# A change to a kernel

A Trainium2 kernel in raw Bass. Each change is traced through the code before it is run; then its result is given, and at the end why.

## The inputs

From the reference program:

~~~python
D_MODEL = 2048
BATCH = 1
SEQ = 256
DEPTH = 1
N_Q_HEADS = 16
N_KV_HEADS = 4
HEAD_DIM = 64
WINDOW = 128
ATTN_BLOCK = 128
N_BUCKETS = 32
MAX_DISTANCE = 128
GLA_HEADS = 4
GLA_DK = D_MODEL // 2 // GLA_HEADS
GLA_DV = D_MODEL // GLA_HEADS
GLA_LOWRANK = 16
GLA_NORMALIZER = 16.0
GLA_CHUNK = 64
D_FF = 5632
CONV_WIDTH = 3
EPS = 1e-6
NEG_INF = -1e30
ATTN_Q_W = N_Q_HEADS * HEAD_DIM
ATTN_KV_W = N_KV_HEADS * HEAD_DIM
GLA_K_W = GLA_HEADS * GLA_DK
GLA_V_W = GLA_HEADS * GLA_DV
IN_SPLITS = (ATTN_Q_W, ATTN_KV_W, ATTN_KV_W, GLA_K_W, GLA_K_W, GLA_V_W, GLA_V_W, GLA_LOWRANK, D_MODEL, D_MODEL)
D_IN = sum(IN_SPLITS)
kernel_name = "hybrid_swa_sink_gla_convffn_adaln"
_drawn_inputs = setup_inputs
def setup_inputs(seed: int = 0) -> dict:
    key = jax.random.key(seed)
    ks = jax.random.split(key, 24)
    f32 = jnp.float32
    L, D = DEPTH, D_MODEL
    def nrm(k, shape, scale):
        return jax.random.normal(k, shape, f32) * scale
    return {
        "x": nrm(ks[0], (BATCH, SEQ, D), 1.0),
        "c": nrm(ks[1], (BATCH, D), 1.0),
        "rel_bias_table": nrm(ks[2], (N_BUCKETS, N_Q_HEADS), 0.5),
        "w_ada": nrm(ks[3], (L, D, 6 * D), D ** -0.5),
        "b_ada": nrm(ks[4], (L, 6 * D), 0.02),
        "norm1_gain": 1.0 + nrm(ks[5], (L, D), 0.02),
        "w_in": nrm(ks[6], (L, D, D_IN), D ** -0.5),
        "q_norm_gain": 1.0 + nrm(ks[7], (L, HEAD_DIM), 0.02),
        "k_norm_gain": 1.0 + nrm(ks[8], (L, HEAD_DIM), 0.02),
        "attn_sinks": nrm(ks[9], (L, N_Q_HEADS), 0.5),
        "w_gk_up": nrm(ks[10], (L, GLA_LOWRANK, GLA_K_W), GLA_LOWRANK ** -0.5),
        "b_gk": nrm(ks[11], (L, GLA_K_W), 0.02),
        "gla_norm_gain": 1.0 + nrm(ks[12], (L, GLA_DV), 0.02),
        "w_branch_attn": nrm(ks[13], (L, ATTN_Q_W, D), ATTN_Q_W ** -0.5),
        "w_branch_gla": nrm(ks[14], (L, GLA_V_W, D), GLA_V_W ** -0.5),
        "w_out": nrm(ks[15], (L, D, D), D ** -0.5),
        "norm2_gain": 1.0 + nrm(ks[16], (L, D), 0.02),
        "w_ffn_up": nrm(ks[17], (L, D, 2 * D_FF), D ** -0.5),
        "ffn_conv_w": nrm(ks[18], (L, CONV_WIDTH, 2 * D_FF), CONV_WIDTH ** -0.5),
        "ffn_conv_b": nrm(ks[19], (L, 2 * D_FF), 0.02),
        "w_ffn_down": nrm(ks[20], (L, D_FF, D), D_FF ** -0.5),
    }
def setup_inputs(seed=0):
    import zlib
    import numpy as np
    out = dict(_drawn_inputs(seed))
    spreads = {}
    factors = {'norm1_gain': 5.208,
     'q_norm_gain': 8.0,
     'k_norm_gain': 8.0,
     'attn_sinks': 200.0,
     'b_gk': 8.0,
     'gla_norm_gain': 8.0,
     'norm2_gain': 14.109,
     'ffn_conv_b': 16.573,
     'rel_bias_table': 5.2}
    for name, (base, spread) in spreads.items():
        noise = np.random.default_rng([zlib.crc32(name.encode()), seed]).standard_normal(out[name].shape)
        drawn = base * np.exp(spread * noise) if base else spread * noise
        out[name] = __import__('jax').numpy.asarray(drawn.astype(out[name].dtype))
    for name, factor in factors.items():
        out[name] = (out[name] * factor).astype(out[name].dtype)
    return out
~~~

## The kernel

This version passes the check below. Parts that the changes do not touch are left out, as marked.

~~~python
from contextlib import ExitStack
import numpy as np
import concourse.bass as bass
from concourse import mybir
F32 = mybir.dt.float32
F32R = mybir.dt.float32r
ALU = mybir.AluOpType
ACT = mybir.ActivationFunctionType
AX = mybir.AxisListType
ds = bass.ds
P = 128
D = 2048
T = 256
KT = D // P
NB = 512
NT = NB // P
HQ, HKV, DH = 16, 4, 64
NBUCKETS, MAXDIST = 32, 128
GH, DK, DV, LR, CH = 4, 256, 512, 16, 64
FF = 5632
FT = FF // P
D_IN = 11792
EPS = 1e-6
MASKED = -1e30
C_AQ, C_AKV, C_GQ, C_GV, C_GR, C_GLR = 0, 1024, 1536, 3584, 5632, 7680
C_GA, C_GB = 7696, 9744
SLOTS = 4
AHEAD = 4
ADA_SLOTS = 4
ADA_W = 1024
ADA_COLS = ADA_W // P
U_GA3 = 24
U_QKV = 32
U_GQK = 56
U_GV = 88
U_GR = 120
U_MERGE = 152
MERGE_UNITS = 8 + 4 + 8
U_WOUT = U_MERGE + 4 * MERGE_UNITS
U_UP = U_WOUT + 32
UP_STEPS = FF // NB
U_DOWN = U_UP + 16 * UP_STEPS
DOWN_UNITS = FT // 2
UNITS = U_DOWN + 4 * DOWN_UNITS
QK_STEPS = ((55, 56, 52), (56, 58, 54), (58, 60, 56))
EARLY = 8
PE_PARTS = ((1, 3), (5, 7), (5, 7), (5, 7), (5, 7), (7,), (7,), (7,))
DVE_PARTS = tuple(tuple(p for p in range(EARLY) if p not in mine) for mine in PE_PARTS)
COLS_BEFORE = tuple(2 * sum(len(p) for p in DVE_PARTS[:q]) for q in range(9))
E_GATE1, E_GATE2 = 4, 8
MOD_TILE = (None, None, 48, 56, 32, 40, 64, 72, 80, 88)
WOUT_EXTRA = ((1, 2, 1, 2), (1, 1, 1, 2), (1, 1, 1, 2), ())
GATE2_FIRST = 12
def one_hot_distances():
    dist = P - 1 - np.arange(P)
    half = NBUCKETS // 2
    large = half + (np.log(np.maximum(dist, 1) / half) / np.log(MAXDIST / half) * (NBUCKETS - half)).astype(np.int64)
    bucket = np.where(dist < half, dist, np.minimum(large, NBUCKETS - 1))
    return (np.arange(NBUCKETS)[:, None] == bucket[None, :]).astype(np.float32)
def merged_free(n):
    return 8 + n // 2 + n % 2
def gate2_tile(d):
    if GATE2_FIRST <= d < GATE2_FIRST + KT:
        return d - GATE2_FIRST
    if GATE2_FIRST + KT < d <= GATE2_FIRST + 2 * KT:
        return d - GATE2_FIRST - 1
def second_unit_of(n):
    return (n // 3, n % 3) if n < 18 else (6 + n % 2, (n - 18) // 2)
class Run:
    def __init__(self, base, i=None, per=0):
        self.base, self.i, self.per = base, i, per
    def at(self, k=0):
        return self.base + k if self.i is None else self.i * self.per + (self.base + k)
    def slot(self, k):
        return (self.base + k) % SLOTS
    def landed(self, k):
        n = 16 * ((self.base + k) // SLOTS + 1)
        return n if self.i is None else self.i * (16 * self.per // SLOTS) + n
class Own:
    def __init__(self, eng, sem):
        self.eng, self.sem, self.n, self.i, self.per = eng, sem, 0, None, 0
    def __call__(self, instruction):
        instruction.then_inc(self.sem, 1)
        self.n += 1
        self.eng.wait_ge(self.sem, self.n if self.i is None else self.i * self.per + self.n)
    def note(self, instruction):
        instruction.then_inc(self.sem, 1)
        self.n += 1
    def enter(self, i, per):
        self.i, self.per, self.start = i, per, self.n
    def leave(self, turns):
        assert self.n - self.start == self.per, (self.n - self.start, self.per)
        self.n, self.i = self.start + turns * self.per, None
def layer(nc, x, c, rel, w_ada, b_ada, g1, w_in, qg, kg, sinks, wgk, bgk, ggla, wba, wbg, wo, g2,
          w_up, conv_w, conv_b, w_dn, onehot, out):
    rel_dram = nc.dram_tensor("bias_by_distance", (HQ, P + 1, P), F32, kind="Internal").ap()
    ga_dram = nc.dram_tensor("ga_before_shift", (4, P, 2, NB), F32, kind="Internal").ap()
# ... lines 98 to 107 left out
    KB = 1024
    base = 16512
    def sb(name, at, shape, dt=F32):
        return nc.alloc_sbuf_tensor_at(name, shape, dt, offset=base + int(at * KB))
# ... lines 112 to 189 left out
    acc_dn = sb("acc_dn", 192, [P, ADA_W])
    ident = sb("ident", 204, [P, P])
    ones = sb("ones", 204.5, [P, P])
    vec = sb("vec", 205, [P, 5, P])
    def small(name, row, col, shape):
        return sb(name, 205 + (row * P + col) * 4 / KB, shape)
# ... lines 196 to 204 left out
    snkrow = sb("snkrow", 131.25, [1, HQ])
    halves = sb("halves", 130.5, [P, P])
    keep = sb("keep", 133, [P, T])
    at = sb("at", 115, [P, 384])
    psum = nc.alloc_psum_tensor("ps", [P, 8, NB], F32)
    ps = psum[:, 0:4].rearrange("p (b c) (j t) -> p b (c j) t", b=2, t=T)
    b4 = psum[:, 4]
    b56 = psum[:, 5:7].rearrange("p c (j t) -> p (c j) t", t=T)
    b7 = psum[:, 7]
    ps_tok = psum[:, 0:4].rearrange("p (b a) n -> p b a n", b=2)
    b56_tok = psum[:, 5:7]
    modp = b4[:, 0:ADA_COLS]
    rs_b = psum[:, 0, 0:T]
    hi_b4 = b4[:, T:2 * T]
    V_BADA = vec[:, 0, 0:96]
    V_G1 = vec[:, 0, 96:112]
    V_C = vec[:, 0, 112:128]
    V_G2 = vec[:, 1, 88:104]
    V_BGK = vec[:, 1, 104:112]
    V_GG = vec[:, 1, 112:116]
    V_QG = vec[:, 1, 116:117]
    V_KG = vec[:, 1, 117:118]
    with ExitStack() as ctx:
        def sem(name):
            return ctx.enter_context(nc.semaphore(name))
# ... lines 230 to 242 left out
        xsq_done, n1_root, n1_rstd, xs_done = sem("xsq_done"), sem("n1_root"), sem("n1_rstd"), sem("xs_done")
        x_tr, xnT_ready = sem("x_tr"), sem("xnT_ready")
        early_full = [sem(f"early_full{i}") for i in range(EARLY)]
        col_done, col_pe, col_sum, col_taken = sem("col_done"), sem("col_pe"), sem("col_sum"), sem("col_taken")
# ... lines 247 to 279 left out
        def rows(dram, n):
            return dram.rearrange("(r f) -> r f", f=n)
        @block.sync
        def _(sp):
            def load(u, k, src):
                if u.base + k >= SLOTS:
                    sp.wait_ge(lo_done, u.at(k - SLOTS + 1))
                sp.dma_start(stage[:, u.slot(k)], src).then_inc(stage_full[u.slot(k)], 16)
            def load_rows(a, k, src, kt, col, to=ada):
                if a.base + k >= ADA_SLOTS:
                    sp.wait_ge(ada_done, a.at(k - ADA_SLOTS + 1))
                col = slice(col, col + ADA_W)
                rows = src[:, kt, col] if isinstance(kt, int) else src[:, ds(kt, 1), col].rearrange("p k n -> p (k n)")
                sp.dma_start(to[:, a.slot(k)], rows).then_inc(ada_full[a.slot(k)], 16)
            def load_mod(e, k, to=ada):
                load_rows(Run(KT * e), k, ada_k, k, MOD_TILE[e] * P, to)
# ... lines 296 to 315 left out
            def save_ga(b):
                sp.wait_ge(ga_out, b + 1)
                sp.dma_start(ga_dram[b], ga_sb[:, b]).then_inc(ga_saved, 16)
            def store(b, t):
                sp.wait_ge(outs_ready, 2 * b + t + 1)
                sp.dma_start(out_t[:, t, b * NB:(b + 1) * NB], outs[:, b, t]).then_inc(stored, 16)
            def gate_bias(dst, tile):
                return sp.dma_start(dst, b_ada[:, tile * P:tile * P + D].broadcast_to([P, D]))
# ... lines 324 to 413 left out
        def _(pool):
            own = Own(pool, pool_own)
            own(pool.memset(ident[:], 1.0))
            own(pool.affine_select(out=ident[:], in_=ident[:], compare_op=ALU.is_equal, fill=0.0, base=0,
                                   pattern=[[-1, P]], channel_multiplier=1))
            own(pool.memset(ones[:], 1.0))
            own(pool.memset(halves[:], 0.0))
            own(pool.memset(halves[0:DH, 0:DH], 1.0))
            own(pool.memset(halves[DH:P, DH:P], 1.0))
            pool.memset(eps[:], EPS).then_inc(consts, 1)
            pool.wait_ge(consts, 1)
            pool.wait_ge(bias_in, 16)
            pool.affine_select(out=bias[:, :, P:2 * P], in_=bias[:, :, P:2 * P], compare_op=ALU.is_ge, fill=MASKED,
                               base=0, pattern=[[0, HQ], [-1, P]], channel_multiplier=1).then_inc(bias_ready, 1)
            pool.wait_ge(bias_ready, 1)
            pool.affine_select(out=bias[:, :, 0:P], in_=bias[:, :, 0:P], compare_op=ALU.is_gt, fill=MASKED,
                               base=0, pattern=[[0, HQ], [1, P]], channel_multiplier=-1).then_inc(bias_ready, 1)
            pool.wait_ge(bias_ready, 2)
            pool.wait_ge(z_sb, 8)
            own(pool.memset(keep[:], 1.0))
            pool.memset(keep[:].rearrange("p (c t) -> p c t", t=CH)[:, :, 0:1], 0.0).then_inc(keep_ready, 1)
            pool.wait_ge(keep_ready, 1)
            pool.wait_ge(pv_done, 4)
            pool.wait_ge(p_ready, 4)
            pool.wait_ge(ps_free[0], 6)
            pool.wait_ge(ps_free[1], 5)
            pool.memset(at[:], 0.0).then_inc(at_zero, 1)
            pool.wait_ge(at_zero, 1)
            for h in range(GH):
                if h:
                    pool.wait_ge(o_ps, h)
                    pool.wait_ge(at_ready, 2 * h)
                pool.tensor_copy(gvh[:].rearrange("p a n -> p (a n)"),
                                 gv[:, h].rearrange("p a n -> p (a n)")).then_inc(gvh_ready, 1)
                pool.wait_ge(gvh_ready, h + 1)
                pool.wait_ge(at_sb, h + 1)
                pool.affine_select(out=at[:, 0:T], in_=at[:, 0:T], compare_op=ALU.is_ge, fill=0.0, base=0,
                                   pattern=[[1, T]], channel_multiplier=-1).then_inc(at_ready, 1)
                pool.wait_ge(at_ready, 2 * h + 1)
                pool.affine_select(out=at[:, T:T + P], in_=at[:, T:T + P], compare_op=ALU.is_ge, fill=0.0, base=0,
                                   pattern=[[1, P]], channel_multiplier=-1).then_inc(at_ready, 1)
                pool.wait_ge(osq_done, h + 1)
                own(pool.tensor_tensor(osq[:, 0:2], osq[:, 0:2], osq[:, 2:4], ALU.add))
                pool.tensor_tensor(osq[:, 0], osq[:, 0], osq[:, 1], ALU.add).then_inc(osq_sum, 1)
        @block.scalar
        def _(act):
            own = Own(act, act_own)
            def hi(u, k):
                act.wait_ge(stage_full[u.slot(k)], u.landed(k))
                if u.base + k >= SLOTS:
                    act.wait_ge(used, u.at(k - SLOTS + 1))
                act.activation(w_hi[:, u.slot(k)], stage[:, u.slot(k)], ACT.Copy).then_inc(hi_done, 1)
            def rstd_of(dst, src, n):
                own(act.activation(dst, src, ACT.Ln, scale=1.0 / n, bias=eps[:, 0:1]))
                return act.activation(dst, dst, ACT.Exp, scale=-0.5)
# ... lines 469 to 481 left out
            def x_from(n):
                b7_pair = b7.rearrange("p (a t) -> p a t", a=2)
                dst, src = ((xnT[:, 0:4], ps[:, 0]), (xnT[:, 4:8], ps[:, 1]), (xnT[:, 8:12], b56),
                            (xnT[:, 12:14], b7_pair), (xnT[:, 14:16], b7_pair))[n]
                act.wait_ge(x_tr, n + 1)
                act.activation(dst, src, ACT.Copy).then_inc(xnT_ready, 1)
            u = Run(0)
            def xa_hi(pair):
                pairs, slot = slice(2 * pair, 2 * pair + 2), slice(2 * (pair % 2), 2 * (pair % 2) + 2)
                act.wait_ge(col_taken, pair // 2 + 1)
                act.wait_ge(xnT_ready, (1, 2, 3, 5)[pair // 2])
                if pair >= 2:
                    act.wait_ge(xa_ready, pair - 1)
# ... lines 495 to 510 left out
            def ga_away(b, out2, done):
                act.wait_ge(used, done)
                if b == 0:
                    act.wait_ge(x_tr, 5)
                act.activation(ga_sb[:, b], out2, ACT.Copy).then_inc(ga_out, 1)
# ... lines 516 to 531 left out
            def tables():
                act.dma_start(relt[:], rel).then_inc(misc_in, 16)
                act.dma_start(hot[:], onehot).then_inc(misc_in, 16)
                act.dma_start(snkrow[:], sinks).then_inc(misc_in, 16)
                act.dma_start(wgk_s[:], wgk[0]).then_inc(misc_in, 16)
# ... lines 537 to 608 left out
            def decays(h):
                act.activation(eg[:], lg[:, 2 * h:2 * h + 2], ACT.Exp, scale=1 / 16).then_inc(gla_exp, 1)
                act.activation(en[:], lg[:, 2 * h:2 * h + 2], ACT.Exp, scale=-1 / 16).then_inc(gla_exp, 1)
            def cross_decays(h):
                act.wait_ge(gla_arg, h + 1)
                act.activation(kx[:], kx[:], ACT.Exp, scale=1 / 16).then_inc(gla_exp, 1)
                act.activation(qx[:], qx[:], ACT.Exp, scale=1 / 16).then_inc(gla_exp, 1)
            def probs_out(g):
                act.wait_ge(p_tr, g + 1)
                own(act.activation(pt[:, 0], b7, ACT.Copy))
                act.activation(pt[:, 1:3], b56, ACT.Copy).then_inc(pt_ready, 1)
            def attended_hi(g):
                act.wait_ge(pv_done, g + 1)
                act.activation(ya_hi[:, 2 * g:2 * g + 2].rearrange("p t (n q) -> p t n q", n=2),
                               b7.rearrange("p (n t q) -> p t n q", n=2, t=2), ACT.Copy).then_inc(yahi_done, 1)
            def exps(g, between):
                act.wait_ge(m_ready, g + 1)
                for t in range(NT):
                    own(act.activation(p0[:, t], p0[:, t], ACT.Exp, bias=nmx[:, 0, t:t + 1], accum_out=rsum[:, 0, t:t + 1]))
                hi(*between)
                for t in range(NT):
                    own(act.activation(p1[:, t], p1[:, t], ACT.Exp, bias=nmx[:, 1, t:t + 1], accum_out=rsum[:, 1, t:t + 1]))
                act.activation(esk[:], esk[:], ACT.Exp).then_inc(exped, 1)
# ... lines 632 to 703 left out
            def merged_hi(i):
                act.wait_ge(m_tr, i + 1)
                act.activation(m_hi[:, 4 * i:4 * i + 4], b56, ACT.Copy).then_inc(mhi_done, 1)
# ... lines 707 to 732 left out
            def x1_turned(b):
                act.wait_ge(x1_tr, b + 1)
                act.activation(x1T[:, 4 * b:4 * b + 4], ps[:, 1] if b == 3 else b56, ACT.Copy).then_inc(x1T_ready, 1)
# ... lines 736 to 761 left out
            with act.Fori(0, UP_STEPS) as i:
                for b, cv in enumerate((cva, cvb)):
                    u = Run(U_UP + 8 * b, i, 16)
                    act.wait_ge(used, u.at(8))
                    act.activation(up[:], psum[:, 4 * (1 - b):4 * (2 - b), T:2 * T], ACT.Copy).then_inc(lo_half, 1)
                    for k in range(8):
                        hi(u, 8 + AHEAD + k)
# ... lines 769 to 786 left out
        def _(dve):
            own = Own(dve, dve_own)
            TT, TS, STT = dve.tensor_tensor, dve.tensor_scalar, dve.scalar_tensor_tensor
            def lo(u, k):
                dve.wait_ge(hi_done, u.at(k + 1))
                TT(w_lo[:, u.slot(k)], stage[:, u.slot(k)], w_hi[:, u.slot(k)].bitcast(F32), ALU.subtract).then_inc(lo_done, 1)
# ... lines 793 to 801 left out
            def take_mod(e):
                dve.wait_ge(mod_red, e + 1)
                m = slice(MOD_TILE[e], MOD_TILE[e] + ADA_COLS)
                TT(mod[:, m], modp, V_BADA[:, m], ALU.add).then_inc(mod_ready, 1)
            def take_ga_col(e):
                dve.wait_ge(mod_red, e + 1)
                dve.tensor_copy(ga_col[:, 8 * e:8 * e + 8], modp).then_inc(mod_ready, 1)
            def take_gate(e, dst, half, banks):
                dve.wait_ge(mod_red, e + 1)
                lo_cols, hi_cols = (slice(half * ADA_W + n * NB, half * ADA_W + (n + 1) * NB) for n in range(2))
                own(TT(dst[:, lo_cols], banks[0], dst[:, lo_cols], ALU.add))
                TT(dst[:, hi_cols], banks[1], dst[:, hi_cols], ALU.add).then_inc(mod_ready, 1)
# ... lines 814 to 832 left out
            def take_scale(q):
                tiles = slice(4 * q, 4 * q + 4)
                dve.wait_ge(col_sum, q + 1)
                own(TT(a1[:, tiles], b4[:, 0:4], V_G1[:, tiles], ALU.mult))
                TT(a1[:, tiles], a1[:, tiles], b1[:, tiles], ALU.add).then_inc(col_taken, 1)
            def take_shift(q):
                tiles = slice(4 * q, 4 * q + 4)
                dve.wait_ge(col_sum, 4 + q + 1)
                TT(mod[:, tiles], b4[:, 0:4], V_BADA[:, tiles], ALU.add).then_inc(col_taken, 1)
            def low_half(pair, there, ready):
                pairs, slot = slice(2 * pair, 2 * pair + 2), slice(2 * (pair % 2), 2 * (pair % 2) + 2)
                dve.wait_ge(there, pair + 1)
                TT(h_lo[:, pairs], hr[:, slot], h_hi[:, pairs].bitcast(F32), ALU.subtract).then_inc(ready, 1)
            def xa_lo(pair):
                low_half(pair, xahi_done, xa_ready)
            def h_of(pair):
                low_half(pair, hhi_done, h_ready)
# ... lines 850 to 944 left out
            def attended_lo(g):
                dve.wait_ge(yahi_done, g + 1)
                TT(ya_lo[:, 2 * g:2 * g + 2].rearrange("p t (n q) -> p t n q", n=2),
                   b7.rearrange("p (n t q) -> p t n q", n=2, t=2),
                   ya_hi[:, 2 * g:2 * g + 2].rearrange("p t (n q) -> p t n q", n=2).bitcast(F32), ALU.subtract).then_inc(ya_ready, 1)
# ... lines 950 to 966 left out
            def soft_probs(g):
                dve.wait_ge(exped, g + 1)
                own(TT(rsum[:], rsum[:], esk[:], ALU.add))
                own(dve.reciprocal(rsum[:], rsum[:]))
                own(TT(p0[:], p0[:], rsum[:, 0].unsqueeze(2).broadcast_to([P, NT, P]), ALU.mult))
                TT(p1[:], p1[:], rsum[:, 1].unsqueeze(2).broadcast_to([P, NT, 2 * P]), ALU.mult).then_inc(p_ready, 1)
# ... lines 973 to 1046 left out
                lo(u, 10)
                dve.wait_ge(rsg_ready, n + 1)
                for j in range(NT):
                    f = STT(out=yt[:, j], in0=b56[:, j], scalar=V_GG[:, j:j + 1], in1=rsg[:], op0=ALU.mult, op1=ALU.mult)
                    own.note(f) if j < NT - 1 else own(f)
                lo(u, 11)
                dve.wait_ge(ps_free[par], 6 + n // 2 + n % 2)
                TT(yt[:], yt[:], sil[:], ALU.mult).then_inc(yt_ready, 1)
                if n == GH - 1:
                    lo(Run(U_MERGE), AHEAD)
                dve.wait_ge(yghi_done, n + 1)
                TT(yg_lo[:, 4 * n:4 * n + 4], yt[:], yg_hi[:, 4 * n:4 * n + 4].bitcast(F32), ALU.subtract).then_inc(yg_ready, 1)
            take_mod(2)
            def merged_lo(i):
                dve.wait_ge(mhi_done, i + 1)
                TT(m_lo[:, 4 * i:4 * i + 4], b56, m_hi[:, 4 * i:4 * i + 4].bitcast(F32), ALU.subtract).then_inc(m_done, 1)
            for i in range(4):
                a = Run(KT * (3 + i))
                first = U_MERGE + i * MERGE_UNITS
                n = 3 * i
                if i:
                    dve.wait_ge(mrg_ready, i)
                for j in range(NT):
                    f = TS(diag[:, j * P:(j + 1) * P], ident[:], ga_col[:, NT * i + j:NT * i + j + 1], None, ALU.mult)
                f.then_inc(diag_ready, 1)
                for k in range(AHEAD, 8 + AHEAD):
                    if i or k > AHEAD:
                        lo(Run(first), k)
                    times_c(a, k - 4, k - 4, first=k == 4)
                    if i and k == AHEAD + 3:
                        merged_lo(i - 1)
                    if k == AHEAD + 4:
                        dve.wait_ge(ga_row, i + 1)
                        dve.wait_ge(ga_in, 16 * (i + 1))
                        TT(sig_a[:], sig_a[:], b4.unsqueeze(1).broadcast_to([P, 2, NB]), ALU.add).then_inc(ga_added, 1)
                for k in range(AHEAD, 4 + AHEAD - 1):
                    lo(Run(first + 8), k)
                    times_c(a, 4 + k, 4 + k)
                dve.wait_ge(used, first + 12)
                dve.wait_ge(siga_done, i + 1)
                TT(mrg[:], ps_tok[:, n % 2], sig_a[:], ALU.mult).then_inc(ps_free[n % 2], 1)
                lo(Run(first + 8), 4 + AHEAD - 1)
                times_c(a, 4 + 4 + AHEAD - 1, 4 + 4 + AHEAD - 1)
                for k in range(AHEAD, 8 + AHEAD - 1):
                    lo(Run(first + 12), k)
                    if k < 8:
                        times_c(a, 8 + k, 8 + k)
                dve.wait_ge(used, first + 20)
                dve.wait_ge(ps_free[(1 + n) % 2], merged_free(n))
                TT(mrg2[:], ps_tok[:, (1 + n) % 2], sig_b[:], ALU.mult).then_inc(ps_free[(1 + n) % 2], 1)
                dve.wait_ge(ps_free[n % 2], merged_free(n + 1))
                dve.wait_ge(ps_free[(1 + n) % 2], merged_free(n + 2))
                TT(mrg[:], mrg[:], mrg2[:], ALU.add).then_inc(mrg_ready, 1)
                lo(Run(first + 12), 8 + AHEAD - 1)
                if i in (0, 3):
                    take_mod(3 + i)
                else:
                    dve.wait_ge(gate1_in, 16)
                    take_gate(3 + i, gate1, i - 1, (b4, b7))
            a = Run(KT * 7)
            kt = 0
            for b in range(4):
                par = (1 + b) % 2
                cols = slice(b * NB, (b + 1) * NB)
                u = Run(U_WOUT + 8 * b)
                for k in range(AHEAD, 7 + AHEAD):
                    lo(u, k)
                    for _ in range(WOUT_EXTRA[b][k - 4] if k < 8 and WOUT_EXTRA[b] else 0):
                        times_c(a, kt, kt, first=kt == 0)
                        kt += 1
                    if b == 0 and k == AHEAD + 3:
                        merged_lo(3)
                    if b == 3 and k == AHEAD + 5:
                        take_mod(7)
                        dve.wait_ge(mod_ready, 8)
                        own(STT(out=a2[:], in0=mod[:, 4 * KT:5 * KT], scalar=1.0, in1=V_G2, op0=ALU.add, op1=ALU.mult))
                dve.wait_ge(x_back[b], 16)
                dve.wait_ge(mod_ready, 6)
                if b < 3:
                    dve.wait_ge(used, u.at(8))
                    TT(gated[:], ps_tok[:, par], gate1[:, cols].unsqueeze(1).broadcast_to([P, 2, NB]), ALU.mult).then_inc(ps_free[par], 1)
                    dve.wait_ge(ps_free[par], 14 + (b + 1) // 2)
                    TT(x1[:, :, cols], gated[:], x1[:, :, cols], ALU.add).then_inc(x1_done, 1)
                else:
                    dve.wait_ge(wout_half, 1)
                    own(TT(gated[:, 0], ps_tok[:, par, 0], gate1[:, cols], ALU.mult))
                    TT(x1[:, 0, cols], gated[:, 0], x1[:, 0, cols], ALU.add).then_inc(x1_half, 1)
                    dve.wait_ge(used, u.at(8))
                    TT(gated[:, 1], ps_tok[:, par, 1], gate1[:, cols], ALU.mult).then_inc(ps_free[par], 1)
                    dve.wait_ge(ps_free[par], 14 + (b + 1) // 2)
                    TT(x1[:, 1, cols], gated[:, 1], x1[:, 1, cols], ALU.add).then_inc(x1_done, 1)
                dve.wait_ge(x1_done, b + 1)
                if b < 3:
                    lo(u, 7 + AHEAD)
            dve.wait_ge(x1sq_done, 8)
            dve.tensor_reduce(rs2[:], ssq[:], AX.X, ALU.add).then_inc(n2_sum, 1)
            lo(Run(U_WOUT + 24), 7 + AHEAD)
            dve.wait_ge(n2_rstd, 1)
            own(dve.reciprocal(rs2[:], rs2[:]))
            for t in range(2):
                f = TS(diag2[:, t * P:(t + 1) * P], ident[:], rs2[:, t:t + 1], None, ALU.mult)
            f.then_inc(diag2_done, 1)
            def h2_f(pair):
                if pair >= 2:
                    dve.wait_ge(h2_ready, pair - 1)
                dve.wait_ge(x1T_ready, pair // 2 + 1)
                for j in range(2):
                    kt = 2 * pair + j
                    f = STT(out=xr[:, kt % 4], in0=x1T[:, kt], scalar=a2[:, kt:kt + 1], in1=rs_b, op0=ALU.mult, op1=ALU.mult)
                    own.note(f) if j == 0 else f.then_inc(h2f, 1)
            def h2_lo_of(pair):
                dve.wait_ge(h2f, pair + 1)
                dve.wait_ge(h2hi_done, pair + 1)
                for j in range(2):
                    kt = 2 * pair + j
                    f = STT(out=h2[:, kt, 1], in0=xr[:, kt % 4], scalar=mod[:, 3 * KT + kt:3 * KT + kt + 1],
                            in1=h2[:, kt, 0].bitcast(F32), op0=ALU.add, op1=ALU.subtract)
                    own.note(f) if j == 0 else f.then_inc(h2_ready, 1)
            dve.wait_ge(rs_row, 1)
            for pair in range(8):
                h2_f(pair)
                if pair:
                    h2_lo_of(pair - 1)
            h2_lo_of(7)
            for k in range(AHEAD, 8 + AHEAD):
                lo(Run(U_UP), k)
            with dve.Fori(0, UP_STEPS) as i:
                own.enter(i, 2 * 7)
                for b, cv in enumerate((cva, cvb)):
                    par = (1 + b) % 2
                    u = Run(U_UP + 8 * b, i, 16)
                    dve.wait_ge(lo_half, i * 2 + (b + 1))
                    TT(up[:], psum[:, 4 * (1 - b):4 * (2 - b), 0:T], up[:], ALU.add).then_inc(ps_free[par], 1)
                    for k in range(8):
                        lo(u, 8 + AHEAD + k)
                        if k < 2:
                            tiles = (2 * k, 2 * k + 1)
                            dve.wait_ge(cv0, i * 8 + (4 * b + 2 * k + 2))
                            for j in tiles:
                                f = STT(out=cv[:, j, 1:T], in0=up[:, j, 0:T - 1], scalar=vec[:, 3, ds(i * NT + (b * FT + j), 1)],
                                        in1=cv[:, j, 1:T], op0=ALU.mult, op1=ALU.add)
                                own.note(f) if j % 2 == 0 else own(f)
                            for j in tiles:
                                f = STT(out=cv[:, j, 2:T], in0=up[:, j, 0:T - 2], scalar=vec[:, 2, ds(i * NT + (b * FT + j), 1)],
                                        in1=cv[:, j, 2:T], op0=ALU.mult, op1=ALU.add)
                                f.then_inc(cv_done, 1) if j == NT - 1 else own.note(f)
                        if k == 3 and b == 1:
                            dve.wait_ge(cv_done, i * 2 + 2)
                            dve.wait_ge(sil_done, i + 1)
                            TT(cvb[:], cva[:], cvb[:], ALU.mult).then_inc(gf_done, 1)
                        if k == 5 and b == 1:
                            dve.wait_ge(ghi_done, i + 1)
                            TT(g_lo[:, ds(i * NT, NT)], cvb[:], g_hi[:, ds(i * NT, NT)].bitcast(F32), ALU.subtract).then_inc(g_ready, 1)
                own.leave(UP_STEPS)
            def block_out(b):
                cols = slice(b * NB, (b + 1) * NB)
                dve.wait_ge(mod_ready, E_GATE2 + 1 + b // 2)
                for t in range(2):
                    if t == 0:
                        dve.wait_ge(down_half, b + 1)
                    else:
                        dve.wait_ge(used, U_DOWN + (b + 1) * DOWN_UNITS)
                    own(TT(ytmp[:, b % 2, t], psum[:, 2 * ((b + 2) % 4) + t], gate2[:, cols], ALU.mult))
                    TT(outs[:, b, t], ytmp[:, b % 2, t], x1[:, t, cols], ALU.add).then_inc(outs_ready, 1)
            for d in range(8 + AHEAD, 4 * DOWN_UNITS):
                lo(Run(U_DOWN), d)
                n = gate2_tile(d)
                if n is not None:
                    times_c(Run(KT * E_GATE2), n, n % KT, acc_dn, n % KT == 0, ada_dn)
                if d == 28:
                    dve.wait_ge(gate2_in, 16)
                    take_gate(E_GATE2, gate2, 0, (psum[:, 0], psum[:, 1]))
                if d == 33:
                    block_out(0)
                if d == 46:
                    block_out(1)
                if d == 52:
                    take_gate(E_GATE2 + 1, gate2, 1, (psum[:, 2], psum[:, 3]))
                if d == 68:
                    block_out(2)
            block_out(3)
        @block.tensor
        def _(pe):
            def mm(out, lhsT, rhs, start, stop=False):
                return pe.matmul(out, lhsT, rhs, start=start, stop=stop, skip_group_check=True)
            def up_unit(u, k, b):
                pe.wait_ge(lo_done, u.at(k + 1))
                s = u.slot(k)
                for q in range(2):
                    kt = 2 * k + q
                    for j in range(NT):
                        cols = slice(j * P, (j + 1) * P)
                        bank = psum[:, 4 * (1 - b) + j]
                        mm(bank, w_hi[:, s, q, cols], h2[:, kt].rearrange("p a t -> p (a t)"), kt == 0)
                        f = mm(bank[:, T:2 * T], w_lo[:, s, q, cols], h2[:, kt, 0], False, kt == KT - 1)
                f.then_inc(used, 1)
            def token_unit(u, k, out2, xh, xl, last, half_done=None):
                pe.wait_ge(lo_done, u.at(k + 1))
                s = u.slot(k)
                order = [(q, t) for q in range(2) for t in range(2)]
                if half_done is not None:
                    order = [(q, t) for t in range(2) for q in range(2)]
                for q, t in order:
                    kt = 2 * k + q
                    tok = slice(t * P, (t + 1) * P)
                    mm(out2[:, t], xh[:, kt, tok], w_hi[:, s, q], kt == 0)
                    mm(out2[:, t], xl[:, kt, tok], w_hi[:, s, q], False)
                    f = mm(out2[:, t], xh[:, kt, tok], w_lo[:, s, q], False, last and q == 1)
                    if half_done is not None and (q, t) == (1, 0):
                        f.then_inc(half_done, 1)
                f.then_inc(used, 1)
            def unit(u, k, par, xh, xl, last, kind="feature"):
                pe.wait_ge(lo_done, u.at(k + 1))
                s = u.slot(k)
                for q in range(2):
                    kt = 2 * k + q
                    end = last and q == 1
                    if kind in ("feature", "keys+values"):
                        for j in range(NT if kind == "feature" else 2):
                            cols = slice(j * P, (j + 1) * P)
                            o = ps[:, par, j] if par < 2 else b56[:, j]
                            mm(o, w_hi[:, s, q, cols], xh[:, kt], kt == 0 and j % 2 == 0)
                            mm(o, w_hi[:, s, q, cols], xl[:, kt], False)
                            f = mm(o, w_lo[:, s, q, cols], xh[:, kt], False, end)
                    if kind == "keys+values":
                        for t in range(2):
                            o = ps[:, par, 2 + t]
                            tok = slice(t * P, (t + 1) * P)
                            mm(o, xh[:, kt, tok], w_hi[:, s, q, T:2 * T], kt == 0 and t == 0)
                            mm(o, xl[:, kt, tok], w_hi[:, s, q, T:2 * T], False)
                            f = mm(o, xh[:, kt, tok], w_lo[:, s, q, T:2 * T], False, end)
                    if kind == "token":
                        for t in range(2):
                            o = ps_tok[:, par, t]
                            tok = slice(t * P, (t + 1) * P)
                            mm(o, xh[:, kt, tok], w_hi[:, s, q], kt == 0)
                            mm(o, xl[:, kt, tok], w_hi[:, s, q], False)
                            f = mm(o, xh[:, kt, tok], w_lo[:, s, q], False, end)
                f.then_inc(used, 1)
            def free(par, n):
                pe.wait_ge(ps_free[par], n)
            def reduce_mod(e):
                pe.wait_ge(ada_done, (e + 1) * KT)
                if e:
                    pe.wait_ge(mod_ready, e)
                for j in range(ADA_COLS):
                    f = mm(b4[:, j:j + 1], acc[:, j * P:(j + 1) * P], ones[:, 0:1], True, True)
                f.then_inc(mod_red, 1)
            def reduce_early(q):
                for part in PE_PARTS[q]:
                    for r in range(2):
                        reduce_rows(q, part, r)
            def reduce_rows(q, part, r):
                first = part == PE_PARTS[q][0] and r == 0
                if first and q:
                    pe.wait_ge(col_taken, q)
                pe.wait_ge(early_full[part], 16 * (q + 1))
                kt = 2 * part + r
                for j in range(NT):
                    f = mm(b4[:, j:j + 1], early[:, part, r, j * P:(j + 1) * P], cact[:, kt:kt + 1], first and j == 0)
                if r == 1:
                    f.then_inc(col_pe, 1)
            def after_first(n):
                q, step = (n + 6) // 6, n % 6
                if q > 7:
                    return
                rows = [(part, r) for part in PE_PARTS[q] for r in range(2)]
                if step < 4 and step >= 4 - len(rows):
                    reduce_rows(q, *rows[step - 4 + len(rows)])
                if step == 4:
                    sum_early(q)
            def sum_early(q):
                pe.wait_ge(col_done, COLS_BEFORE[q + 1])
                for j in range(NT):
                    f = mm(b4[:, j:j + 1], colacc[:, q % 2, j * P:(j + 1) * P], ones[:, 0:1], False, True)
                f.then_inc(col_sum, 1)
            def spread_mod(e, sums, banks):
                pe.wait_ge(ada_done, (e + 1) * KT)
                pe.wait_ge(mod_ready, e)
                mm(banks[0], ones[:], sums[:, 0:NB], True, True)
                mm(banks[1], ones[:], sums[:, NB:2 * NB], True, True).then_inc(mod_red, 1)
            pe.wait_ge(consts, 1)
            pe.wait_ge(c_in, 16 * 3)
            pe.transpose(b7[:, 0:P], vrows[:, 0, :], ident[:]).then_inc(vec_tr, 1)
            pe.wait_ge(cact_ready, 1)
            reduce_early(0)
            def turn_x(kt):
                pe.wait_ge(xs_done, 2 if kt < 4 else 4)
                if kt == 12:
                    pe.wait_ge(vec_ready, 1)
                if kt == 14:
                    pe.wait_ge(xnT_ready, 4)
                dst = ps[:, kt // 4, kt % 4] if kt < 8 else b56[:, kt - 8] if kt < 12 else b7[:, kt % 2 * T:(kt % 2 + 1) * T]
                for t in range(2):
                    f = pe.transpose(dst[:, t * P:(t + 1) * P], x_tok[:, t, kt * P:(kt + 1) * P], ident[:])
                if kt in (3, 7, 11, 13, 15):
                    f.then_inc(x_tr, 1)
            for kt in range(8):
                turn_x(kt)
            def head_sums(b):
                pe.wait_ge(qk_sq, b + 1)
                if b:
                    free(0, 1)
                if b == 2:
                    pe.wait_ge(qk_rstd, 2)
                for j in range(0, NT if b else 2, 2):
                    dst = ps[:, 0, j:j + 2] if b else b7.rearrange("p (j t) -> p j t", j=2)
                    f = mm(dst, halves[:], sq[:, j:j + 2], True, True)
                f.then_inc(qk_sum, 1)
            def first_unit(n):
                if n < U_GA3:
                    k, b = n // 3, n % 3
                    token_unit(Run(n - k), k, (b56_tok, ps_tok[:, 0], ps_tok[:, 1])[b], h_hi, h_lo, k == 7)
                else:
                    token_unit(Run(U_GA3), n - U_GA3, b56_tok, h_hi, h_lo, n == U_QKV - 1)
            def second_unit(n):
                k, b = second_unit_of(n)
                unit(Run(U_QKV + n - k), k, b, h_hi, h_lo, k == 7, "feature" if b else "keys+values")
            sum_early(0)
            for kt in range(8, 14):
                turn_x(kt)
            for n in range(U_GA3):
                if n % 3 == 0:
                    pe.wait_ge(xa_ready, n // 3 + 1)
                if n < 3:
                    pe.wait_ge(xnT_ready, (3, 1, 2)[n])
                first_unit(n)
                if n == 2:
                    turn_x(14)
                    turn_x(15)
                after_first(n)
            pe.wait_ge(ga_out, 1)
            for n in range(U_GA3, U_QKV):
                first_unit(n)
                if n == 26:
                    pe.wait_ge(vec_in, 16 * 11)
                    for m, r in enumerate((118, 88, 88, 88)):
                        pe.transpose(b7[:, m * P:m * P + r], vrows[0:r, 1 + m, :], ident[0:r, 0:r]).then_inc(vec_tr, 1)
                after_first(n)
            for n in range(24):
                k, b = second_unit_of(n)
                pe.wait_ge(h_ready, k + 1)
                if n < 3:
                    pe.wait_ge(ga_out, n + 2)
                second_unit(n)
                after_first(U_QKV + n)
                if n == 16:
                    pe.wait_ge(misc_in, 16 * 5)
                    pe.wait_ge(vec_ready, 2)
                    mm(b7[0:HQ, 0:P], relt[:], hot[:], True, True).then_inc(rel_ps, 1)
                    mm(b7[:, P:P + HQ], ones[0:1, :], snkrow[:], True, True).then_inc(snk_ps, 1)
                if n == 20:
                    pe.wait_ge(snk_ready, 1)
                    head_sums(0)
                if n == 23:
                    head_sums(1)
            pe.wait_ge(wgl_ready, 1)
            pe.wait_ge(col_taken, 8)
            o = b4[0:LR, T:2 * T]
            for kt in range(KT):
                mm(o, wgl_hi[:, kt], h_hi[:, kt], kt == 0)
                mm(o, wgl_hi[:, kt], h_lo[:, kt], False)
                f = mm(o, wgl_lo[:, kt], h_hi[:, kt], False, kt == KT - 1)
            f.then_inc(glr_ps, 1)
            head_sums(2)
            def scores(g):
                for t in range(NT):
                    half = t % 2
                    rows = slice(DH * half, DH * (half + 1))
                    q = qT[rows, 2 * g + t // 2]
                    kk = (kT if g % 2 == half else kS)[rows, g // 2]
                    mm(b56[:, 2 * half + t // 2], q[:, P:2 * P], kk, True, True)
                    o = b7[:, (t // 2) * P:(t // 2 + 1) * P] if half == 0 else b4[:, T + (t // 2) * P:T + (t // 2 + 1) * P]
                    f = mm(o, q[:, 0:P], kk[:, 0:P], True, True)
                f.then_inc(scored, 1)
            def probs_back(g):
                pe.wait_ge(p_ready, g + 1)
                for t in range(NT):
                    pe.transpose(b7[:, t * P:(t + 1) * P], p0[:, t], ident[:])
                for kb in range(2):
                    for t in range(NT):
                        f = pe.transpose(b56[:, 2 * kb + t // 2, (t % 2) * P:(t % 2 + 1) * P], p1[:, t, kb * P:(kb + 1) * P], ident[:])
                f.then_inc(p_tr, 1)
            def attend(g):
                pe.wait_ge(pt_ready, g + 1)
                for half in range(2):
                    rows = slice(DH * half, DH * (half + 1))
                    vals = [vt[:, kb, g * DH:(g + 1) * DH] for kb in range(2)]
                    probs = [pt[:, n].rearrange("p (h q) -> p h q", q=P)[:, half:NT:2] for n in range(3)]
                    mm(b7[rows, 0:T], vals[0], probs[0], True, True)
                    mm(b7[rows, T:2 * T], vals[0], probs[1], True)
                    f = mm(b7[rows, T:2 * T], vals[1], probs[2], False, True)
                f.then_inc(pv_done, 1)
            for n in range(4):
                par = (1 + n) % 2
                u = Run(U_GQK + 8 * n)
                free(par, (3 + n) // 2 if par == 0 else 1 + n // 2)
                for k in range(8):
                    unit(u, k, par, h_hi, h_lo, k == 7)
                    if n == 2 and k == 4:
                        pe.wait_ge(glrT_sb, 1)
                        pe.wait_ge(qk_rstd, 3)
                        pe.wait_ge(ps_free[0], 2)
                        pe.wait_ge(snk_ready, 1)
                        for m in range(8):
                            if m == 6:
                                pe.wait_ge(z_sb, 4)
                            zp = b56[:, m] if m < 4 else b7[:, (m - 4) * T:(m - 3) * T] if m < 6 else b56[:, m - 6]
                            mm(zp, wgk_s[:, m * P:(m + 1) * P], glrT[:], True, True).then_inc(z_ps, 1)
                    if n == 3 and k == 4:
                        pe.wait_ge(k_swapped, 32)
                        pe.wait_ge(z_sb, 8)
                        scores(0)
            for g in range(4):
                par = (1 + g) % 2
                u = Run(U_GV + 8 * g)
                free(par, (7 + g) // 2)
                for k in range(8):
                    unit(u, k, par, h_hi, h_lo, k == 7, "token")
                    if g == 0 and k == 0:
                        pe.wait_ge(m_ready, 1)
                        reduce_mod(0)
                    if k == 1:
                        probs_back(g)
                    if k == 2:
                        attend(g)
                    if k == 4 and g < 3:
                        pe.wait_ge(ya_ready, g + 1)
                        pe.wait_ge(mod_ready, 1)
                        scores(g + 1)
            for n in range(GH):
                par = (1 + n) % 2
                u = Run(U_GR + 8 * n)
                free(par, 5 + (n + 1) // 2)
                for k in range(2):
                    unit(u, k, par, h_hi, h_lo, False)
                    if n == 0 and k == 0:
                        reduce_mod(1)
                pe.wait_ge(ya_ready, 4)
                pe.wait_ge(gla_ready, n + 1)
                lo64, hi64 = slice(0, CH), slice(CH, P)
                for rows, c0, w, keys, k0, queries, q0 in (
                        (lo64, 0, CH, ki, 0, qd, 0), (lo64, CH, CH, kx, 0, qd, CH), (lo64, 2 * CH, 2 * CH, kx, 0, qx, 0),
                        (lo64, T, CH, ki, 2 * CH, qd, 2 * CH), (lo64, T + CH, CH, kx, 2 * CH, qd, 3 * CH),
                        (hi64, CH, CH, ki, CH, qd, CH), (hi64, 2 * CH, CH, kx, CH, qd, 2 * CH), (hi64, 3 * CH, CH, kx, CH, qx, 2 * CH),
                        (hi64, T + CH, CH, ki, 3 * CH, qd, 3 * CH)):
                    for q in range(2):
                        f = mm(b7[rows, c0:c0 + w], keys[:, q, k0:k0 + CH], queries[:, q, q0:q0 + w], q == 0, q == 1)
                f.then_inc(at_ps, 1)
                for k in range(2, 5):
                    unit(u, k, par, h_hi, h_lo, False)
                pe.wait_ge(at_ready, 2 * n + 2)
                pe.wait_ge(gvh_ready, n + 1)
                for j in range(NT):
                    cols = slice(j * P, (j + 1) * P)
                    mm(b56[:, j], gvh[:, 0, cols], at[:, 0:T], j % 2 == 0)
                    f = mm(b56[:, j, P:T], gvh[:, 1, cols], at[:, T:T + P], False, True)
                f.then_inc(o_ps, 1)
                for k in range(5, 7):
                    unit(u, k, par, h_hi, h_lo, False)
                pe.wait_ge(osq_sum, n + 1)
                pe.wait_ge(mod_ready, 2)
                mm(hi_b4, ones[:], osq[:, 0], True, True).then_inc(oss_ps, 1)
                unit(u, 7, par, h_hi, h_lo, True)
            pe.wait_ge(rsg_ready, 4)
            reduce_mod(2)
            def merged_back(i):
                pe.wait_ge(mrg_ready, i + 1)
                for j in range(NT):
                    for t in range(2):
                        f = pe.transpose(b56[:, j, t * P:(t + 1) * P], mrg[:, t, j * P:(j + 1) * P], ident[:])
                f.then_inc(m_tr, 1)
            for i in range(4):
                first = U_MERGE + i * MERGE_UNITS
                for b, (units, xh, xl) in enumerate(((8, h_hi, h_lo), (4, ya_hi, ya_lo), (8, yg_hi, yg_lo))):
                    n = 3 * i + b
                    par = (1 + n) % 2
                    free(par, 7 + (n + 1) // 2)
                    if b == 2:
                        pe.wait_ge(yg_ready, 4)
                    for k in range(units):
                        token_unit(Run(first), k, ps_tok[:, par], xh, xl, k == units - 1)
                        if b == 0 and k == 1:
                            if i:
                                merged_back(i - 1)
                            pe.wait_ge(diag_ready, i + 1)
                            pe.wait_ge(mod_ready, 3 + i)
                            mm(b4, ones[:], diag[:], True, True).then_inc(ga_row, 1)
                    first += units
                pe.wait_ge(ga_added, i + 1)
                if i in (0, 3):
                    reduce_mod(3 + i)
                else:
                    spread_mod(3 + i, acc, (b4, b7))
            def x1_turn(b):
                pe.wait_ge(x1_done, b + 1)
                if b == 0:
                    pe.wait_ge(m_done, 4)
                elif b < 3:
                    pe.wait_ge(x1T_ready, b)
                for j in range(NT):
                    for t in range(2):
                        cols = slice((NT * b + j) * P, (NT * b + j + 1) * P)
                        f = pe.transpose((ps[:, 1] if b == 3 else b56)[:, j, t * P:(t + 1) * P], x1[:, t, cols], ident[:])
                f.then_inc(x1_tr, 1)
            for b in range(4):
                par = (1 + b) % 2
                u = Run(U_WOUT + 8 * b)
                free(par, 13 + (b + 1) // 2)
                for k in range(8):
                    if b == 0:
                        pe.wait_ge(m_done, 4 if k >= 6 else k // 2 + 1)
                    token_unit(u, k, ps_tok[:, par], m_hi, m_lo, k == 7, wout_half if b == 3 and k == 7 else None)
                    if b and k == 3:
                        x1_turn(b - 1)
                    if b == 0 and k == 1:
                        merged_back(3)
                    if b == 3 and k == 4:
                        reduce_mod(7)
            x1_turn(3)
            pe.wait_ge(diag2_done, 1)
            pe.wait_ge(ps_free[0], 16)
            mm(rs_b, ones[:], diag2[:], True, True).then_inc(rs_row, 1)
            pe.wait_ge(x1T_ready, 3)
            pe.wait_ge(mod_ready, 8)
            with pe.Fori(0, UP_STEPS) as i:
                for b in range(2):
                    par = (1 + b) % 2
                    u = Run(U_UP + 8 * b, i, 16)
                    free(par, i + (15 + b))
                    for k in range(8):
                        if b == 0:
                            pe.wait_ge(h2_ready, k + 1)
                        up_unit(u, k, b)
            for b in range(4):
                u = Run(U_DOWN + DOWN_UNITS * b)
                if b % 2 == 0:
                    pe.wait_ge(ps_free[1 - b // 2], 26 + b // 2)
                if b >= 2:
                    pe.wait_ge(mod_ready, E_GATE2 + b - 1)
                for k in range(DOWN_UNITS):
                    if b == 0 and k % 2 == 0:
                        pe.wait_ge(g_ready, k // 2 + 1)
                    out2 = psum[:, 2 * ((b + 2) % 4):2 * ((b + 2) % 4) + 2]
                    token_unit(u, k, out2, g_hi, g_lo, k == DOWN_UNITS - 1, down_half if k == DOWN_UNITS - 1 else None)
                    if b == 1 and k == 3:
                        pe.wait_ge(ps_free[0], 27)
                        spread_mod(E_GATE2, acc_dn, (psum[:, 0], psum[:, 1]))
                    if b == 2 and k == 3:
                        spread_mod(E_GATE2 + 1, acc_dn, (psum[:, 2], psum[:, 3]))
_INS = ["x", "c", "rel_bias_table", "w_ada", "b_ada", "norm1_gain", "w_in", "q_norm_gain", "k_norm_gain",
        "attn_sinks", "w_gk_up", "b_gk", "gla_norm_gain", "w_branch_attn", "w_branch_gla", "w_out",
        "norm2_gain", "w_ffn_up", "ffn_conv_w", "ffn_conv_b", "w_ffn_down"]
def kernel(**inputs):
    import concourse.bacc as bacc
    from concourse.bass_utils import run_bass_kernel_spmd
    nc = bacc.Bacc("TRN2", target_bir_lowering=False, num_devices=1)
    arrays = {f"in_{name}": np.ascontiguousarray(inputs[name]) for name in _INS}
    arrays["in_onehot"] = one_hot_distances()
    args = [nc.dram_tensor(n, a.shape, mybir.dt.from_np(a.dtype), kind="ExternalInput").ap() for n, a in arrays.items()]
    out = nc.dram_tensor("out", (1, T, D), F32, kind="ExternalOutput").ap()
    layer(nc, *args, out)
    r = run_bass_kernel_spmd(nc, [arrays], core_ids=[0])
    return r.results[0]["out"]
~~~

## The check

Each version is built for the chip and then run in the instruction-level simulator with its race detector on. The run must end, and the outputs must be finite and agree with the reference within bounds. A version can fail by a data race, a semaphore race, a deadlock, NaN or inf, wrong values, a read of memory that it has not written, or a refusal by the build. The simulator fills memory that was never written with NaN and refuses most reads of bytes that still belong to an earlier tile.

## Change 1, to the kernel above

~~~diff
--- before.py
+++ after.py
@@ -1229,6 +1229,9 @@
         def _(pe):
             def mm(out, lhsT, rhs, start, stop=False):
                 return pe.matmul(out, lhsT, rhs, start=start, stop=stop, skip_group_check=True)
+            def keep_busy(bank, n):
+                for _ in range(n):
+                    mm(bank[:, 0:P], ones[:], ident[:], True, True)
             def up_unit(u, k, b):
                 pe.wait_ge(lo_done, u.at(k + 1))
                 s = u.slot(k)
@@ -1328,7 +1331,9 @@
             pe.wait_ge(consts, 1)
             pe.wait_ge(c_in, 16 * 3)
             pe.transpose(b7[:, 0:P], vrows[:, 0, :], ident[:]).then_inc(vec_tr, 1)
+            keep_busy(psum[:, 3], 8)
             pe.wait_ge(cact_ready, 1)
+            keep_busy(psum[:, 3], 8)
             reduce_early(0)
             def turn_x(kt):
                 pe.wait_ge(xs_done, 2 if kt < 4 else 4)
@@ -1343,6 +1348,7 @@
                     f.then_inc(x_tr, 1)
             for kt in range(8):
                 turn_x(kt)
+            keep_busy(psum[:, 5], 6)
             def head_sums(b):
                 pe.wait_ge(qk_sq, b + 1)
                 if b:
@@ -1363,8 +1369,11 @@
                 k, b = second_unit_of(n)
                 unit(Run(U_QKV + n - k), k, b, h_hi, h_lo, k == 7, "feature" if b else "keys+values")
             sum_early(0)
+            keep_busy(psum[:, 5], 2)
             for kt in range(8, 14):
                 turn_x(kt)
+            pe.wait_ge(xnT_ready, 1)
+            keep_busy(psum[:, 0], 4)
             for n in range(U_GA3):
                 if n % 3 == 0:
                     pe.wait_ge(xa_ready, n // 3 + 1)
@@ -1563,10 +1572,13 @@
                         merged_back(3)
                     if b == 3 and k == 4:
                         reduce_mod(7)
+            keep_busy(b7, 5)
             x1_turn(3)
+            keep_busy(b7, 5)
             pe.wait_ge(diag2_done, 1)
             pe.wait_ge(ps_free[0], 16)
             mm(rs_b, ones[:], diag2[:], True, True).then_inc(rs_row, 1)
+            keep_busy(b7, 10)
             pe.wait_ge(x1T_ready, 3)
             pe.wait_ge(mod_ready, 8)
             with pe.Fori(0, UP_STEPS) as i:
~~~

### Trace

1. Diff, in order.
- `keep_busy(bank, n)`: n fp32 matmuls, `ones` stationary, `ident` moving, to columns 0:128, start and stop both true. It increments no semaphore.
- Eight go to bank 3 before `cact_ready` and eight after it.
- Six go to bank 5 after `turn_x(0..7)`, and two more after `sum_early(0)`.
- A new wait `xnT_ready >= 1`, then four to bank 0, before the first units.
- Five to bank 7 before `x1_turn(3)`, five after it, ten after the `rs_row` matmul.

2. Operands. Pool fills `ident` and `ones` under `own`, which waits for each, then `eps` increments `consts`. PE has passed `pe.wait_ge(consts, 1)` before the first helper call. No printed line rewrites either tile, and both end below `vec` at 205 KiB. The shape is [128,128] x [128,128] to 512 bytes of one 2 KiB bank. The existing `mm(b4, ones[:], diag[:], True, True)` has the same kind of operands and a wider output, and the TensorE output must be PSUM, which it is.

3. Does `start=True` erase an open group? The Trainium skill's PSUM page says such a matmul clears the written-bits of the whole bank in the quadrants it writes, not only its 128 columns. Each target bank must therefore hold no open group, and its columns 0:128, which the helper overwrites, no unread data.

4. Bank 3, first two calls. Before them PE has written only bank 7 (`vec_tr`). Bank 3 is next written by `turn_x(6)` and `turn_x(7)`: ps[:,1,2] and ps[:,1,3], all four 128-column pieces. Matmuls complete in program order, so the junk is overwritten before `x_tr` reaches 2. `reduce_early(0)` opens its group in bank 4, which is untouched. The ACT squares behind `xsq_done` are in omitted lines, so where the elementwise squares go is not visible; no printed line puts them in bank 3.

5. Bank 5. After `turn_x(7)` ACT may read banks 0-3 through `x_from(0)` and `x_from(1)`; bank 5 is separate. `x_from(2)` reads `b56` only at `x_tr >= 3`, signalled after kt=11. `turn_x(8)` and `turn_x(9)` rewrite bank 5 in full, columns 0:512, after both helper calls. The bank 4 group runs from `reduce_early(0)` through `sum_early(0)`, and bank 5 does not enter it.

6. Bank 0. Could the four matmuls overwrite transposed x? `x_from(0)` copies ps[:,0], banks 0 and 1, and its completion is `xnT_ready` 1. The added wait stands in front. ACT may still be in `x_from(1)`, on banks 2 and 3, or on `b56` and bank 7. The first real user is `first_unit(1)` into `ps_tok[:,0]`, whose kt=0 matmul has start true, so no junk is accumulated.

7. Can that wait deadlock? `x_from(0)` needs `x_tr >= 1`, signalled at kt=3. PE at n=0 already needs `xnT_ready >= 3` before issuing anything further, so the new threshold of 1 asks nothing extra. It clears nothing, and the increments all come from ACT in order, so no semaphore race follows.

8. Bank 7 before `x1_turn(3)`. Its last written data are the gate sums of `spread_mod(5, acc, (b4, b7))`. `take_gate(5)` reads them, with the bank-7 half carrying the increment to `mod_ready` 6. Is PE past that? At b=3, k=4 it ran `reduce_mod(7)`, which waits `mod_ready >= 7`. That closes the DVE read. Older attention and GLA users come before: `ya_ready` and `at_ready` were waited on PE.

9. At this point DVE reads `ps_tok[:, par]` with b=3, par=0, banks 0 and 1; `take_mod(7)` reads bank 4; ACT copies `b56` for `x1_turned(2)`. No printed reader uses bank 7. The ACT squares behind `x1sq_done` are in omitted lines, so their destination is not visible.

10. The other two bank 7 calls. `x1_turn(3)` writes ps[:,1], banks 2 and 3; `rs_b` lies in bank 0 and is not touched by the last ten. In the loop at i=0, b=0, `up_unit` uses banks 4-7 after `free(1, 15)`, and kt=0 has start true for bank 7, j=3. A middle or last trip has no helper call. ACT reads bank 7 only after `used` reaches `u.at(8)`, by which time the junk has been replaced.

11. No increment was added, so `used`, `mod_red` and `x_tr` keep their counts. The helper results are 1.0 everywhere, since a column of `ident` sums to one, and they are never consumed.

12. Forecast. The riskiest new writes are bank 0 over x, closed by `pe.wait_ge(xnT_ready, 1)`, and bank 7 over the gate, closed by `mod_ready >= 7` in `reduce_mod(7)`. The remaining risk is an omitted ACT scratch destination in bank 3 or 7. The printed lines point to a pass.

Verdict before the run: it passes the check (chance of passing: 85 in 100).

### Result

The version passed the check. It also gave the right result on a Trainium2 chip.

## Why change 1 passed

A near version read memory that it had not written, or went out of bounds:

~~~text
RuntimeError: Attempt to read data for sbuf tensor halves_142 (id: 99) accessed memory that's potentially conflicting with
  - gate1_103 (line 111, 
~~~

From that version to this one:

~~~diff
--- before.py
+++ after.py
@@ -1232,5 +1232,5 @@
             def keep_busy(bank, n):
                 for _ in range(n):
-                    mm(bank[:, 0:P], ones[:], halves[:], True, True)
+                    mm(bank[:, 0:P], ones[:], ident[:], True, True)
             def up_unit(u, k, b):
                 pe.wait_ge(lo_done, u.at(k + 1))
~~~

The easiest place to break is the moving operand of `mm(bank[:, 0:P], ones[:], ident[:], True, True)`. The helper runs at the start of the kernel and again around `x1_turn(3)`, so both operands must still hold their bytes that late.

`ident` does: `x1_turn(3)` transposes with `ident[:]`, and `diag2` is built from it. `ones` does too, since the `rs_b` matmul reads it. They sit at 204 and 204.5 KiB, up to `vec` at 205.

The near version differs only in `halves[:]`. That tile sits at 130.5 KiB, and its last printed reader is `head_sums(2)`. The message says that its bytes conflict with `gate1`, whose placement is left out. `take_gate(4, ...)` and `take_gate(5, ...)` write `gate1` before the late calls, so the failing read is likely the first `keep_busy(b7, 5)`; the message does not name the call. The rule, that most reads of bytes now belonging to another tile are refused, comes from the stated check; the message shows that this read is among them.

The outputs are also safe. The matmul starts a group and, by the Trainium skill's PSUM page, clears the whole bank's written-bits, so no group may be open there. Bank 0 is guarded by `pe.wait_ge(xnT_ready, 1)`, and bank 7 by the `mod_ready` wait of 7 in `reduce_mod(7)`.

The trace in hindsight. Steps 6 and 8 decided the PSUM side: `x_from(0)` gives `xnT_ready` 1, and `take_gate(5)` gives `mod_ready` 6, below the 7 awaited.

Step 2 found when `ident` and `ones` are written and that no printed line rewrites them. It did not ask whether another tile takes their bytes before the late calls, the risk the near version shows. Step 12 ranked banks 0 and 7 as riskiest and left operand lifetime out.

Steps 4 and 9 rested on left-out lines for the squares' scratch. The pass shows no conflict reported there in the simulator, and the chip run gave the right result.

To carry over. When a filler matmul is called both early and late in a kernel with hand-placed tiles, check each SBUF operand's bytes at the last call, not only its first write, and check that its PSUM bank holds no open group or unread data.
